# A change to a kernel

A Trainium2 kernel in Tile for eight cores. Each change is traced through the code before it is run; then its result is given, and at the end why.

## The inputs

From the reference program:

~~~python
D_MODEL = 1024
BATCH = 1
SEQ = 1024
DEPTH = 1
N_HEADS_DIFF = 8
HEAD_DIM_DIFF = 64
V_DIM_DIFF = 2 * HEAD_DIM_DIFF
Q_BLOCK = 128
N_HEADS_GLA = 4
KEY_DIM_GLA = D_MODEL // 2 // N_HEADS_GLA
VAL_DIM_GLA = D_MODEL // N_HEADS_GLA
GLA_RANK = 16
GLA_TAU = 16.0
GLA_CHUNK = 64
N_GROUPS = 4
EXPERTS_PER_GROUP = 8
N_EXPERTS = N_GROUPS * EXPERTS_PER_GROUP
TOP_K_IN_GROUP = 2
D_EXPERT = D_MODEL // 2
MOE_BLOCK = 128
LN_EPS = 1e-5
DEEPNORM_ALPHA = (2.0 * DEPTH) ** 0.25
DEEPNORM_BETA = (8.0 * DEPTH) ** -0.25
W_QA = N_HEADS_DIFF * 2 * HEAD_DIM_DIFF
W_KA = N_HEADS_DIFF * 2 * HEAD_DIM_DIFF
W_VA = N_HEADS_DIFF * V_DIM_DIFF
W_QB = N_HEADS_GLA * KEY_DIM_GLA
W_KB = N_HEADS_GLA * KEY_DIM_GLA
W_VB = N_HEADS_GLA * VAL_DIM_GLA
W_GB = N_HEADS_GLA * VAL_DIM_GLA
W_AB = GLA_RANK
W_GATES = 2 * D_MODEL
IN_WIDTHS = (W_QA, W_KA, W_VA, W_QB, W_KB, W_VB, W_GB, W_AB, W_GATES)
D_IN = W_QA + W_KA + W_VA + W_QB + W_KB + W_VB + W_GB + W_AB + W_GATES
~~~

The reference program's inputs, by name, type and shape, before any split over the cores:

~~~text
x: bfloat16 [1, 1024, 1024]
c: bfloat16 [1, 1024]
w_ada: bfloat16 [1, 1024, 6144]
b_ada: bfloat16 [1, 6144]
w_in: bfloat16 [1, 1024, 8208]
b_gates: bfloat16 [1, 2048]
w_alpha: bfloat16 [1, 16, 512]
b_alpha: bfloat16 [1, 512]
lambda_q1: bfloat16 [1, 64]
lambda_k1: bfloat16 [1, 64]
lambda_q2: bfloat16 [1, 64]
lambda_k2: bfloat16 [1, 64]
diff_norm_g: bfloat16 [1, 128]
gla_norm_g: bfloat16 [1, 256]
w_branch_a: bfloat16 [1, 1024, 1024]
w_branch_b: bfloat16 [1, 1024, 1024]
w_out: bfloat16 [1, 1024, 1024]
ln1_g: bfloat16 [1, 1024]
ln1_b: bfloat16 [1, 1024]
w_router_g: bfloat16 [1, 1024, 4]
b_router_g: bfloat16 [1, 4]
w_router_e: bfloat16 [1, 1024, 32]
b_router_e: bfloat16 [1, 32]
w_gate_e: bfloat16 [1, 32, 1024, 512]
w_up_e: bfloat16 [1, 32, 1024, 512]
w_down_e: bfloat16 [1, 32, 512, 1024]
ln2_g: bfloat16 [1, 1024]
ln2_b: bfloat16 [1, 1024]
~~~

## The kernel

This version passes the check below. Parts that the changes do not touch are left out, as marked.

~~~python
from contextlib import ExitStack
from concourse import bass, mybir
from concourse.libnrt import get_dma_mask_from_physical, logical_to_physical_core_id
from concourse.masks import make_identity
from concourse.kernels.custom_comms.mesh import (
    tile_mesh_allgather_device,
    tile_mesh_alltoall_device,
)
G8 = [list(range(8))]
W8 = ("core_a", "core_b", "hbm")
BF = mybir.dt.bfloat16
F16 = mybir.dt.float16
F32 = mybir.dt.float32
I32 = mybir.dt.int32
A = mybir.ActivationFunctionType
OP = mybir.AluOpType
# ... lines 17 to 19 left out
ALPHA = 2.0 ** 0.25
# ... lines 21 to 27 left out
def kernel(tc, ins, outs):
    nc = tc.nc
    V, S, P, T = nc.vector, nc.scalar, nc.gpsimd, nc.tensor
# ... lines 31 to 36 left out
    with es:
        dram = es.enter_context(tc.tile_pool(name="dram", bufs=1, space=bass.MemoryType.DRAM))
        cp = es.enter_context(tc.sbuf_pool(name="const", bufs=1))
        sp2 = es.enter_context(tc.sbuf_pool(name="small2", bufs=2))
        big = es.enter_context(tc.sbuf_pool(name="big", bufs=1))
        ps = es.enter_context(tc.psum_pool(name="ps", bufs=1))
        def B(off_kb, shape, dt, name):
            return big.tile(shape, dt, name=name, offset=int(off_kb * KB))
        def PS(bank, shape, dt, name):
            return ps.tile(shape, dt, name=name, offset=2 * KB * bank)
        mmc = [0]
        def mm(shape, dt=F32):
            mmc[0] ^= 1
            return PS(mmc[0], shape, dt, f"mm{mmc[0]}")
        x_sb = cp.tile([128, 1024], BF, name="x_sb")
        nc.sync.dma_start(out=x_sb[:], in_=ins["x"][0])
# ... lines 53 to 71 left out
        ident = cp.tile([128, 128], BF, name="ident")
        make_identity(nc, ident[:])
# ... lines 74 to 83 left out
        V.tensor_copy(out=cf[:], in_=ccol[:])
        ce = cp.tile([128, 1], F32, name="ce")
        S.activation(ce[:], cf[:], A.Tanh, scale=0.5)
        V.tensor_scalar(out=ce[:], in0=ce[:], scalar1=0.5, scalar2=0.5, op0=OP.mult, op1=OP.add)
        cond = cp.tile([128, 1], BF, name="cond")
        V.tensor_tensor(out=cond[:], in0=cf[:], in1=ce[:], op=OP.mult)
        def ln_stats(src, tag):
            st = sp2.tile([128, 2, 6], F32, name="lnst")
            for hh in range(2):
                V.bn_stats(out=st[:, hh, :], in_=src[:, 512 * hh:512 * hh + 512])
            mv = sp2.tile([128, 2], F32, name="lnmv")
            V.bn_aggr(out=mv[:], in_=st[:].rearrange("p a b -> p (a b)"))
            rs = sp2.tile([128, 1], F32, name="lnrs")
            P.tensor_scalar(out=rs[:], in0=mv[:, 1:2], scalar1=EPS, scalar2=None, op0=OP.add)
            done = P.tensor_tensor(out=rs[:], in0=rs[:], in1=neghalf[:, 0:1], op=OP.pow)
            return mv, rs, done
        mv, rs, ln1_done = ln_stats(x_sb, "ln1")
        xh = B(126.5, [128, 1024], BF, "xh")
        V.tensor_scalar(out=xh[:], in0=x_sb[:], scalar1=mv[:, 0:1], scalar2=rs[:], op0=OP.subtract, op1=OP.mult)
        ps_t = [PS(6, [128, 512], BF, "tp"), PS(1, [128, 512], BF, "mm1")]
        for k in range(8):
            T.transpose(ps_t[k // 4][:, 128 * (k % 4):128 * (k % 4) + 128], xh[:, 128 * k:128 * k + 128], ident[:])
        xhT = B(128.5, [128, 1024], BF, "xhT")
        xh_done = V.tensor_copy(out=xhT[:, 0:512], in_=ps_t[0][:])
        S.copy(xhT[:, 512:1024], ps_t[1][:])
        ps_a = PS(7, [128, 48], F32, "po")
# ... lines 110 to 113 left out
        ps_b = PS(0, [128, 48], BF, "mm0")
        T.transpose(ps_b[:], bada[:], ident[0:48, 0:48])
        V.tensor_copy(out=badT[:], in_=ps_b[:])
        ps_w = PS(0, [128, 512], F32, "mm0")
        for j in range(15):
            T.matmul(ps_w[:], lhsT=ident[:], rhs=x_sb[:, 0:512], start=True, stop=True)
        V.tensor_copy(out=adap[:, 0:16], in_=ps_a[:, 0:16])
# ... lines 121 to 141 left out
        for at, off in ((0, 2048), (128, 4096), (272, 5120)):
# ... lines 143 to 207 left out
        with tc.manual_schedule(engines={ET.Activation, ET.DVE}):
# ... lines 209 to 211 left out
            for k in range(8):
                uk = u[:, :, k, :]
                if k in (2, 6):
                    S.activation(uk, uk, A.Identity, scale=sc1p[:, k:k + 1], bias=adaT[:, k:k + 1])
# ... lines 216 to 271 left out
        live = {}
# ... lines 273 to 284 left out
        def half(hh):
            return slice(512 * hh, 512 * hh + 512)
        def mmt(bank, key, shape, dt=F32):
            live[key] = PS(bank, shape, dt, f"mm{bank}")
            return live[key]
        def chunk(w, key, hh, sl):
            p_ = mmt(sl["mm"][0], (key, hh), [128, 512])
            for k in range(8):
                T.matmul(p_[:], lhsT=w[:, k, :], rhs=u[:, 4 * hh:4 * hh + 4, k, :], start=(k == 0), stop=(k == 7))
        def qk(hh, ks):
            if ks[0] == 0:
                live["q", hh] = PS(2 + hh, [128, 512], F32, f"ckq{hh}")
                live["k", hh] = PS(4 + hh, [128, 512], F32, f"ckk{hh}")
# ... lines 298 to 303 left out
        def _(sl):
            live["ada"] = PS(7, [128, 48], F32, "po")
# ... lines 306 to 317 left out
        def _(sl):
            live["arow0"] = B(152, [128, 1024], F32, "arow0")
            spread_mm(0, sl["mm"])
# ... lines 321 to 324 left out
        def _(hh, sl):
            p_ = live.pop(("q", hh))
            for c in range(2):
                S.activation(qA[c][0:64, half(hh)], p_[64 * c:64 * c + 64, :], A.Copy, scale=0.125)
        @family("evk")
        def _(hh, sl):
            p_ = live.pop(("k", hh))
            for c in range(2):
                if hh == 1:
                    V.tensor_copy(out=kA[c][0:64, half(hh)], in_=p_[64 * c:64 * c + 64, :])
                else:
                    S.copy(kA[c][0:64, half(hh)], p_[64 * c:64 * c + 64, :])
        @family("tok")
        def _(b, sl):
            p_ = mmt(sl["mm"][0], ("tok", b), [128, 512])
# ... lines 340 to 342 left out
        def _(b, sl):
            p_ = live["tok", b]
            S.copy(Vv[:, b, :], p_[:, 0:272])
            t = sp2.tile([128, 128], F32, name="tg")
            S.activation(t[:], p_[:, 272:400], A.Tanh, scale=0.5)
# ... lines 348 to 361 left out
        def _(sl):
            S.activation(lsum[:], lsum[:], A.Exp)
        @task("sv3")
        def _(sl):
            V.tensor_tensor(out=nlam[:], in0=lsum[:, 1:2], in1=lsum[:, 0:1], op=OP.subtract)
# ... lines 367 to 371 left out
        def _(ic, sl):
            i, c = divmod(ic, 10)
            L = 128 * (i + 1)
            if c == 0:
                live["su", i] = sp2.tile([128, 2], F32, name="su")
            p_ = PS(2 + 2 * c, [128, 512 if i < 4 else 1024], F32, f"S{c}")
            nh = (L + 511) // 512
            for hh in range(nh):
                e = min(L, 512 * hh + 512)
                last = hh == nh - 1
                T.matmul(p_[:, 512 * hh:e], lhsT=qA[c][:, 128 * i:128 * i + 128], rhs=kA[c][:, 512 * hh:e], start=True, stop=not last)
                if last:
                    T.matmul(p_[:, L - 128:L], lhsT=ident[:], rhs=cmask[:], start=False, stop=True)
            live["S", ic] = p_
        @family("M")
        def _(ic, sl):
            L = 128 * (ic // 10 + 1)
            nm = sp2.tile([128, 1], F32, name=f"nm{ic % 10}")
            V.tensor_reduce(out=nm[:], in_=live["S", ic][:, 0:L], axis=AX.X, op=OP.max, negate=True)
            live["nm", ic] = nm
        @family("E")
        def _(ic, sl):
# ... lines 394 to 399 left out
            S.activation(pt[:, 0:L], live.pop(("S", ic))[:, 0:L], A.Exp, bias=live.pop(("nm", ic))[:], accum_out=live["su", i][:, c:c + 1])
            live["P", ic] = pt
        @family("BL")
        def _(i, sl):
            L = 128 * (i + 1)
            su = live["su", i]
            r = sp2.tile([128, 2], F32, name="r")
            V.reciprocal(out=r[:], in_=su[:])
            cn = sp2.tile([128, 1], F32, name="cn")
# ... lines 409 to 414 left out
        def _(i, sl):
            lim = sp2.tile([128, 2], F32, name="lim")
            P.tensor_tensor(out=lim[:], in0=big2[:], in1=live.pop(("su", i))[:, 0:1].to_broadcast([128, 2]), op=OP.mult)
            r2 = sp2.tile([128, 1], F32, name="r2")
# ... lines 419 to 421 left out
        def _(i, sl):
            pt_ = PS(6, [128, 1024], BF, "tp")
            at = live.pop(("at", i))
            for j in range(i + 1):
                T.transpose(pt_[:, 128 * j:128 * j + 128], at[:, 128 * j:128 * j + 128], ident[:])
            live["tp", i] = pt_
        @family("C")
        def _(i, sl):
# ... lines 430 to 432 left out
            S.copy(aT[:, 0:L], live.pop(("tp", i))[:, 0:L])
            live["aT", i] = aT
        @family("PV")
        def _(i, sl):
            po = PS(7, [128, 128], F32, "po")
# ... lines 438 to 442 left out
        def _(i, sl):
            lim = live.pop(("lim", i))
            oc = sp2.tile([128, 128], F32, name="oc")
# ... lines 446 to 448 left out
        def _(i, sl):
            jk = sp2.tile([128, 128], F32, name="jk")
            sq = sp2.tile([128, 4], F32, name="sq")
            S.activation(jk[:], live["oc", i][:], A.Square, scale=live["r2", i][:], accum_out=sq[:, 0:1])
# ... lines 453 to 465 left out
        def _(sl):
            p_ = mmt(sl["mm"][0], "dt", [16, 1024], BF)
            for b in range(8):
                T.transpose(p_[:, 128 * b:128 * b + 128], Vv[:, b, 256:272], ident[:])
        @task("da")
        def _(sl):
            live["abT"] = B(174.75, [16, 1024], BF, "abT")
            S.copy(live["abT"][:], live.pop("dt")[:])
        @family("dl")
        def _(hh, sl):
            q_ = mmt(sl["mm"][0], ("dl", hh), [128, 512])
            T.matmul(q_[:], lhsT=walp[:], rhs=live["abT"][:, half(hh)], start=True, stop=True)
        @family("db")
        def _(hh, sl):
            S.activation(az[:, half(hh)], live["dl", hh][:], A.Abs, bias=balf[:])
        @family("dz")
        def _(hh, sl):
            S.activation(z[:, half(hh)], live.pop(("dl", hh))[:], A.Identity, bias=balf[:])
        @task("dlog")
        def _(sl):
            S.activation(az[:], az[:], A.Exp, scale=-1.0)
            S.activation(az[:], az[:], A.Ln, bias=1.0)
        @task("ds1")
        def _(sl):
            V.scalar_tensor_tensor(out=z[:], in0=z[:], scalar=0.0, in1=az[:], op0=OP.min, op1=OP.subtract)
# ... lines 491 to 494 left out
        def _(sl):
            V.tensor_tensor(out=D[:], in0=Gc[:], in1=Gc[:, :, 31:32].to_broadcast([128, 16, 64]), op=OP.subtract)
# ... lines 497 to 500 left out
        def _(sl):
            S.activation(az[:], D[:].rearrange("p c t -> p (c t)"), A.Exp, scale=-1.0 / 16)
        @task("de2")
        def _(sl):
            S.activation(Ac[:], Gc[:, :, 63], A.Exp, scale=1.0 / 16)
            S.activation(Bc[:], D[:, :, 63], A.Exp, scale=1.0 / 16)
            S.activation(Cc[:], Gc[:, :, 31], A.Exp, scale=1.0 / 16)
        @task("de3")
        def _(sl):
            S.activation(z[:], D[:].rearrange("p c t -> p (c t)"), A.Exp, scale=1.0 / 16)
        for j, (nm_, w_) in enumerate((("ga", w_ga), ("gb", w_gb))):
            fams[nm_] = lambda hh, sl, w_=w_, nm_=nm_: chunk(w_, nm_, hh, sl)
            fams[nm_ + "e"] = lambda hh, sl, j=j, nm_=nm_: S.activation(gT[:, 4 * hh:4 * hh + 4, j, :], live.pop((nm_, hh))[:].rearrange("p (b t) -> p b t", t=128), A.Tanh, scale=0.5, bias=bgn[:, j:j + 1])
# ... lines 514 to 516 left out
        def _(hh, sl):
            V.tensor_tensor(out=kd[:, half(hh)], in0=live.pop(("kb", hh))[:], in1=az[:, half(hh)], op=OP.mult)
        @family("qbe")
        def _(hh, sl):
            V.scalar_tensor_tensor(out=qd[:, half(hh)], in0=live.pop(("qb", hh))[:], scalar=128.0 ** -0.5, in1=z[:, half(hh)], op0=OP.mult, op1=OP.mult)
        @family("gf")
        def _(q, sl):
            p_ = mmt(sl["mm"][0], ("gf", q), [128, 512], BF)
            for jj in range(4):
                b = 4 * q + jj
                T.transpose(p_[:, 128 * jj:128 * jj + 128], kd[:, 128 * b:128 * b + 128], ident[:])
        @family("gc")
        def _(q, sl):
# ... lines 530 to 534 left out
            S.copy(live["kt"][:, half(q)], live.pop(("gf", q))[:])
        @family("gk")
        def _(q, sl):
            kt = live["kt"]
            for hh in range(2):
                p_ = mmt(sl["mm"][hh], ("gk", q, hh), [128, 4, 128])
# ... lines 541 to 551 left out
        @family("st")
# ... lines 553 to 564 left out
        def _(q, sl):
            p_ = mmt(sl["mm"][0], ("gi", q), [128, 4, 128])
# ... lines 567 to 575 left out
        def _(q, sl):
            cs = live["cs"]
            p_ = mmt(sl["mm"][0], ("go", q), [128, 2, 128])
# ... lines 579 to 586 left out
        def _(q, sl):
            for jj in range(2):
                jk = sp2.tile([128, 128], F32, name="jk")
                S.activation(jk[:], live["go", q][:, jj, :], A.Square, accum_out=sssq[:, 2 * q + jj:2 * q + jj + 1])
# ... lines 591 to 594 left out
        def _(sl):
            sv_ = sssq[:].rearrange("p (b o) -> p b o", o=1)
            V.tensor_copy(out=SNDb[:, :, 128:129], in_=sv_)
            return V.tensor_tensor(out=SNDb[:, :, 129:130], in0=sv_, in1=SNDb[:, :, 128:129], op=OP.subtract)
# ... lines 599 to 610 left out
"""
        spp = {}
        def spread_mm(q, banks):
            spp[q] = []
            for half_, bank in enumerate(banks):
                p_ = PS(bank, [128, 512], F32, f"mm{bank}")
                for jj in range(4):
                    k = 8 * q + 4 * half_ + jj
                    T.matmul(p_[:, 128 * jj:128 * jj + 128], lhsT=ahi[:, k:k + 1].to_broadcast([128, 128]), rhs=ident[:], start=True, stop=False)
                    T.matmul(p_[:, 128 * jj:128 * jj + 128], lhsT=alo[:, k:k + 1].to_broadcast([128, 128]), rhs=ident[:], start=False, stop=True)
                spp[q].append(p_)
        def spread_out(q, row):
            for half_, p_ in enumerate(spp.pop(q)):
                S.copy(row[:, half(half_)], p_[:])
        def ada_take():
            V.tensor_reduce(out=adaT[:, 16:48], in_=adaR2[:].rearrange("p r j -> p j r"), axis=AX.X, op=OP.add)
            V.tensor_tensor(out=adaT[:, 16:48], in0=adaT[:, 16:48], in1=badT[:, 16:48], op=OP.add)
            V.tensor_scalar(out=adaT[:, 16:24], in0=adaT[:, 16:24], scalar1=0.5, scalar2=None, op0=OP.mult)
            V.tensor_scalar(out=adaT[:, 32:40], in0=adaT[:, 32:40], scalar1=1.0, scalar2=None, op0=OP.add)
            V.tensor_copy(out=ahi[:], in_=adaT[:, 16:48])
            V.tensor_tensor(out=alo[:], in0=adaT[:, 16:48], in1=ahi[:], op=OP.subtract)
        res_slots = {"m": "mm", "P": "P", "a": "at", "A": "aT"}
        with tc.collective(replica_groups=G8, shared_outs=[gts[:], adaR2[:], RCV[:], RCVb[:]], sems=4) as cc:
            sg_, s2, s0, s1 = cc.sems
            @task("gts")
            def _(sl):
                cc.remote_dma_broadcast_einops(gts[:], gT[:].rearrange("p b j t -> p b (j t)"), remote_sem=sg_, rearrange="R P S F -> S P R F")
                cc.remote_dma_broadcast_einops(adaR2[:], adap[:, 16:48], remote_sem=s2, repeat="R p f -> S p R f")
            with tc.manual_schedule(engines={ET.PE, ET.Activation, ET.DVE}):
                @task("adw")
                def _(sl):
                    cc.wait_inc(s2, 16, acquire=[adaR2[:]])
                    cc.wait_inc(sg_, 16, acquire=[gts[:]])
                for entry in ORDER.split():
                    nm, _, slots = entry.partition(":")
                    sl = {}
                    for ch in slots.split("."):
                        if ch:
                            sl[res_slots[ch[0]]] = [int(x) for x in ch[1:]]
                    if nm in tasks:
                        got = tasks[nm](sl)
                    else:
                        fam = nm.rstrip("0123456789")
                        got = fams[fam](int(nm[len(fam):]), sl)
                    if nm == "gs" or fam == "FN":
                        last_dve = got
            cc.remote_dma_broadcast_einops(RCV[:], SND[:], remote_sem=s0, rearrange="R P S F -> S P R F")
            cc.remote_dma_broadcast_einops(RCVb[:], SNDb[:], remote_sem=s1, rearrange="R P S F -> S P R F")
            for t in (wu, wd):
                for g in range(4):
                    tc.keep_in_program_order(P.memset(t[0:1, g, 0, 0:1], 0.0))
            cc.wait_inc(s0, 16, acquire=[RCV[:]])
            cc.wait_inc(s1, 16, acquire=[RCVb[:]])
        rows = {}
        for j, nm in enumerate(["ln1_g", "ln1_b", "ln2_g", "ln2_b"]):
            t = B(144 + 2 * j, [128, 1024], BF, "row_" + nm)
            nc.sync.dma_start(out=t[:], in_=ins[nm][0].partition_broadcast(128))
            rows[nm] = t
        load_expert(wu, "w_up_e", 8)
        load_expert(wd, "w_down_e", 4)
        arow = [live["arow0"]] + [B(152 + 4 * q, [128, 1024], F32, f"arow{q}") for q in range(1, 4)]
        g1row, sh2row, sc2row, g2row = arow
        def spread(q, banks):
            spread_mm(q, banks)
            spread_out(q, arow[q])
        ssq8 = cp.tile([128, 8], F32, name="ssq8")
        rs4 = cp.tile([128, 4], F32, name="rs4")
        diag = B(182, [128, 4, 128], BF, "diag")
        oaT = B(174, [128, 8, 128], BF, "oaT")
        obT = B(176, [128, 8, 128], BF, "obT")
        mixT = B(172, [128, 8, 128], BF, "mixT")
        ta = [B(168 + 2 * q, [128, 4, 128], F32, f"ta{q}") for q in range(2)]
        tb = [B(178 + 2 * q, [128, 4, 128], F32, f"tb{q}") for q in range(2)]
        pab = {}
        cut = 768
        lo_, hi_ = slice(0, cut), slice(cut, 1024)
        def branch(q, j, w, src):
            p_ = PS(2 + 2 * q + j, [128, 4, 128], F32, f"br{q}{j}")
            for jj in range(4):
                n = 4 * q + jj
                for k in range(8):
                    T.matmul(p_[:, jj, :], lhsT=w[:, k, 128 * n:128 * n + 128], rhs=src[:, k, :], start=(k == 0), stop=(k == 7))
            pab[q, j] = p_
        def stats(src, done):
            st = sp2.tile([128, 2, 6], F32, name="lnst")
# ... lines 696 to 701 stand in the diff
            P.tensor_scalar(out=rs[:, 0:1], in0=mv[:, 1:2], scalar1=EPS, scalar2=None, op0=OP.add)
            P.tensor_tensor(out=rs[:, 0:1], in0=rs[:, 0:1], in1=neghalf[:, 0:1], op=OP.pow)
            P.tensor_scalar(out=rs[:, 1:2], in0=mv[:, 0:1], scalar1=rs[:, 0:1], scalar2=-1.0, op0=OP.mult, op1=OP.mult)
            return mv, rs
        def norm_affine(out, src, mv, rs, grow, brow, tmp, split=True):
            if not split:
                for c_ in (half(0), half(1)):
                    V.scalar_tensor_tensor(out=tmp[:, c_], in0=src[:, c_], scalar=mv[:, 0:1], in1=grow[:, c_], op0=OP.subtract, op1=OP.mult)
                    V.scalar_tensor_tensor(out=out[:, c_], in0=tmp[:, c_], scalar=rs[:, 0:1], in1=brow[:, c_], op0=OP.mult, op1=OP.add)
                return
            S.activation(tmp[:, hi_], src[:, hi_], A.Identity, scale=rs[:, 0:1], bias=rs[:, 1:2])
            P.tensor_tensor(out=tmp[:, hi_], in0=tmp[:, hi_], in1=grow[:, hi_], op=OP.mult)
            P.tensor_tensor(out=out[:, hi_], in0=tmp[:, hi_], in1=brow[:, hi_], op=OP.add)
            for c_ in (half(0), slice(512, cut)):
                V.scalar_tensor_tensor(out=tmp[:, c_], in0=src[:, c_], scalar=mv[:, 0:1], in1=grow[:, c_], op0=OP.subtract, op1=OP.mult)
                V.scalar_tensor_tensor(out=out[:, c_], in0=tmp[:, c_], scalar=rs[:, 0:1], in1=brow[:, c_], op0=OP.mult, op1=OP.add)
        with tc.manual_schedule(engines={ET.PE, ET.Activation, ET.DVE}):
            for hf in range(2):
                p_ = PS(6 + hf, [128, 512], BF, f"oat{hf}")
                for jj in range(4):
                    T.transpose(p_[:, 128 * jj:128 * jj + 128], RCV[:, 4 * hf + jj, 0:128], ident[:])
                o_ = oaT[:, 4 * hf:4 * hf + 4, :].rearrange("p k t -> p (k t)")
                if hf == 0:
                    S.copy(o_, p_[:])
                else:
                    V.tensor_copy(out=o_, in_=p_[:])
            branch(0, 0, wba, oaT)
            branch(1, 0, wba, oaT)
            V.tensor_tensor(out=ssq8[:], in0=RCVb[:, :, 128], in1=RCVb[:, :, 129], op=OP.add)
            V.tensor_reduce(out=rs4[:], in_=ssq8[:].rearrange("p (h two) -> p h two", two=2), axis=AX.X, op=OP.add)
            P.tensor_scalar(out=rs4[:], in0=rs4[:], scalar1=1.0 / 256, scalar2=EPS, op0=OP.mult, op1=OP.add)
            rs4_done = P.tensor_tensor(out=rs4[:], in0=rs4[:], in1=neghalf[:], op=OP.pow)
            for h in range(4):
                V.tensor_scalar(out=diag[:, h, :], in0=ident[:], scalar1=rs4[:, h:h + 1], scalar2=None, op0=OP.mult)
            for hf in range(2):
                p_ = PS(6 + hf, [128, 512], F32, f"obt{hf}")
                for jj in range(4):
                    k = 4 * hf + jj
                    T.matmul(p_[:, 128 * jj:128 * jj + 128], lhsT=RCVb[:, k, 0:128], rhs=diag[:, k // 2, :], start=True, stop=True)
                o_ = obT[:, 4 * hf:4 * hf + 4, :].rearrange("p k t -> p (k t)")
                if hf == 0:
                    S.copy(o_, p_[:])
                else:
                    V.tensor_copy(out=o_, in_=p_[:])
            for q in range(2):
                V.scalar_tensor_tensor(out=ta[q][:], in0=gts[:, 4 * q:4 * q + 4, 0:128], scalar=1.0, in1=pab[q, 0][:], op0=OP.add, op1=OP.mult)
            spread(1, (0, 1))
            branch(0, 1, wbb, obT)
            branch(1, 1, wbb, obT)
            for q in range(2):
                V.scalar_tensor_tensor(out=tb[q][:], in0=gts[:, 4 * q:4 * q + 4, 128:256], scalar=1.0, in1=pab[q, 1][:], op0=OP.add, op1=OP.mult)
                V.tensor_tensor(out=mixT[:, 4 * q:4 * q + 4, :], in0=ta[q][:], in1=tb[q][:], op=OP.add)
            spread(2, (6, 7))
            py = [PS(hh, [128, 512], F32, f"mm{hh}") for hh in range(2)]
            for kk, hh in ((0, 0), (0, 1), (4, 0), (4, 1)):
                for k in range(kk, kk + 4):
                    T.matmul(py[hh][:], lhsT=mixT[:, k, :], rhs=wo[:, k, half(hh)], start=(k == 0), stop=(k == 7))
            spread(3, (4, 5))
            h1 = B(178, [128, 1024], F32, "h1")
            def h1_half(hh):
                V.tensor_tensor(out=h1[:, half(hh)], in0=py[hh][:], in1=g1row[:, half(hh)], op=OP.mult)
                V.scalar_tensor_tensor(out=h1[:, half(hh)], in0=x_sb[:, half(hh)], scalar=ALPHA, in1=h1[:, half(hh)], op0=OP.mult, op1=OP.add)
            mv, rs = stats(h1, h1_half)
            x1 = B(168, [128, 1024], F32, "x1")
            norm_affine(x1, h1, mv, rs, rows["ln1_g"], rows["ln1_b"], h1)
            mv, rs = stats(x1, lambda hh: None)
            u2 = B(174, [128, 1024], BF, "u2")
            norm_affine(u2, x1, mv, rs, sc2row, sh2row, h1)
        Wt = cp.tile([128, 8, 4], F32, name="Wt")
        Wt2 = cp.tile([128, 8, 4], F32, name="Wt2")
        Wd = cp.tile([128, 8, 4], F32, name="Wd")
        lg = cp.tile([128, 36], F32, name="lg")
        ngm = cp.tile([128, 1], F32, name="ngm")
        eg = cp.tile([128, 4], F32, name="eg")
        gw = cp.tile([128, 1], F32, name="gw")
        pen = cp.tile([128, 4], F32, name="pen")
        elm = cp.tile([128, 4, 8], F32, name="elm")
        m8 = cp.tile([128, 8], F32, name="m8")
        w12 = cp.tile([128, 4], F32, name="w12")
        u2T = B(172, [128, 8, 128], BF, "u2T")
        tbl = cp.tile([1, 1], F32, name="tbl")
        with tc.collective(replica_groups=G8, shared_outs=[u_all[:, :], Wd[:]], sems=3) as cc:
            s0, s1, s2 = cc.sems
            n0 = cc.remote_dma_broadcast_einops(u_all[:, 0:512], u2[:, 0:512], remote_sem=s0, repeat="R p f -> S (R p) f")
            with tc.manual_schedule(engines={ET.PE, ET.Activation, ET.DVE}):
                for hf in range(2):
                    p_ = PS(6 + hf, [128, 512], BF, f"u2t{hf}")
                    for jj in range(4):
                        k = 4 * hf + jj
                        T.transpose(p_[:, 128 * jj:128 * jj + 128], u2[:, 128 * k:128 * k + 128], ident[:])
                    o_ = u2T[:, 4 * hf:4 * hf + 4, :].rearrange("p k t -> p (k t)")
                    if hf == 0:
                        S.copy(o_, p_[:])
                    else:
                        V.tensor_copy(out=o_, in_=p_[:])
                pl = PS(2, [128, 36], F32, "pl")
# ... lines 798 to 801 left out
                S.activation(eg[:], lg[:, 0:4], A.Exp, bias=ngm[:], accum_out=gw[:])
# ... lines 803 to 806 left out
                V.tensor_tensor(out=w12[:, 2:3], in0=m8[:, 1:2], in1=m8[:, 0:1], op=OP.subtract)
                S.activation(w12[:, 2:3], w12[:, 2:3], A.Exp)
                S.activation(tbl[:], neghalf[0:1, 0:1], A.Silu)
# ... lines 810 to 821 left out
        E_MAX = 3
# ... lines 823 to 834 left out
            ke = cp.tile([128, E_MAX], F32, name="ke")
            P.iota(ke[:], pattern=[[256, E_MAX]], base=-768, channel_multiplier=0, **iota)
            kx = cp.tile([128, 4, 3], F32, name="kx")
            P.iota(kx[:], pattern=[[0, 4], [256, 3]], base=256, channel_multiplier=0, **iota)
            k1 = cp.tile([1, 4], F32, name="k1")
            P.memset(k1[:], 1024.0)
            P.memset(k1[:, 0:1], 0.0)
            one5 = cp.tile([128, 5], F32, name="one5")
            P.memset(one5[:], 1.0)
            vals = cp.tile([128, 8, 4], BF, name="vals")
            P.iota(vals[:, :, 0:1], pattern=[[0, 8], [0, 1]], base=0, channel_multiplier=1, **iota)
            P.iota(vals[:, :, 1:2], pattern=[[128, 8], [0, 1]], base=2048, channel_multiplier=0, **iota)
            nxz = cp.tile([128, 5], F32, name="nxz")
            P.memset(nxz[:], 0.0)
            czz = cp.tile([128, 5], F32, name="czz")
            P.memset(czz[:], 0.0)
        c4 = czz[:, 1:5]
        xg = [B(32 + 2 * j, [128, 1024], BF, f"xg{j}") for j in range(8)]
        xgx = [B(178 + 2 * j, [128, 1024], BF, f"xgx{j}") for j in range(2)]
        xTg = [B(48 + 4 * j, [128, 8, 256], BF, f"xTg{j}") for j in range(2)]
        hT = [B(56 + 2 * j, [128, 4, 256], BF, f"hT{j}") for j in range(2)]
        sgt = [B(60 + j, [128, 2, 256], BF, f"sgt{j}") for j in range(2)]
        yr = [B(62 + 2 * j, [128, 1024], BF, f"yr{j}") for j in range(8)]
        with tc.issue_after(rs4_done.ins):
            for t in xg:
                P.memset(t[:], 0.0)
        pgu = [PS(j, [128, 2, 256], F32, f"pgu{j}") for j in range(4)]
        M = cp.tile([128, 8, 4], BF, name="M")
        wtk = cp.tile([128, 8, 1], F32, name="wtk")
        pcnt = PS(7, [128, 128], F32, "pcnt")
        Mf = M[:].rearrange("p b g -> p (b g)")
        pos = cp.tile([128, 8, 4], F32, name="pos")
        posb = cp.tile([128, 8], F32, name="posb")
        pin = cp.tile([128, 8], F32, name="pin")
        pii = cp.tile([128, 8], I32, name="pii")
        pti = cp.tile([128, 8], F32, name="pti")
        OHp = B(174, [128, 8, 128], BF, "OHp")
        OHi = cp.tile([128, 8, 8], BF, name="OHi")
        Vt = cp.tile([128, 8, 8, 4], BF, name="Vt")
        sidx = cp.tile([128, 8 + 2 * E_MAX], I32, name="sidx")
        wsl = cp.tile([128, 8 + 2 * E_MAX], F32, name="wsl")
        gx = cp.tile([128, 4, 3], F32, name="gx")
        xs = cp.tile([128, 5], F32, name="xs")
        gex = cp.tile([128, E_MAX, 4], F32, name="gex")
        prx = cp.tile([128, E_MAX, 4], F32, name="prx")
        wvx = cp.tile([128, 4], F32, name="wvx")
        fs = cp.tile([128, E_MAX], F32, name="fs")
        fsj = cp.tile([128, 2 * E_MAX], F32, name="fsj")
        dcx = cp.tile([1, 4], F32, name="dcx")
        nex = cp.tile([1, E_MAX], F32, name="nex")
        act = cp.tile([1, 4, 2], F32, name="act")
        ri = cp.tile([1, 16], I32, name="ri")
        rx = cp.tile([1, 16], I32, name="rx")
        r_n, r_t, r_en, r_eg, r_tot = 0, 4, 0, 4, 8
        def slots_of(first, n):
            V.tensor_tensor(out=OHi[:, :, 0:n], in0=first.rearrange("p (o i) -> p o i", o=1).to_broadcast([128, 8, n]), in1=pti[:].rearrange("p (b o) -> p b o", o=1).to_broadcast([128, 8, n]), op=OP.is_equal)
            for q in range(4):
                V.tensor_tensor(out=Vt[:, :, 0:n, q], in0=OHi[:, :, 0:n], in1=vals[:, :, q:q + 1].to_broadcast([128, 8, n]), op=OP.mult)
        def slots_mm(bank, n):
            ps_ = PS(bank, [128, 8, 4], F32, f"pslot{bank}")
            for b in range(8):
                T.matmul(ps_[:, 0:n, :], lhsT=OHp[:, b, :], rhs=Vt[:, b, 0:n], start=(b == 0), stop=(b == 7))
            return ps_
        def slots_done(ps_, lo, n):
            sv = sp2.tile([128, 8, 4], F32, name="sv")
            V.tensor_copy(out=sv[:, 0:n], in_=ps_[:, 0:n])
            V.scalar_tensor_tensor(out=sidx[:, lo:lo + n], in0=sv[:, 0:n, 1], scalar=-2048.0, in1=sv[:, 0:n, 0], op0=OP.add, op1=OP.add)
            V.tensor_tensor(out=wsl[:, lo:lo + n], in0=sv[:, 0:n, 2], in1=sv[:, 0:n, 3], op=OP.add)
        why = "counts lie in 0..1024 by construction"
        def load_pe(col, lo, hi, t=ri):
            return nc.values_load(t[0:1, col:col + 1], engines=[ET.PE], min_val=lo, max_val=hi, skip_runtime_bounds_check_because=why)
        def loads_pe(col, n, lo, hi):
            _, v = nc.values_load_multi_w_load_instructions(ri[0:1, col:col + n], engines=[ET.PE], min_val=lo, max_val=hi, skip_runtime_bounds_check_because=why)
            return v
        scat = []
        def gather(t, i):
            P.indirect_dma_start(out=t[:], out_offset=None, in_=u_all[:, :], in_offset=bass.IndirectOffsetOnAxis(ap=sidx[:, i:i + 1], axis=0), bounds_check=1023, oob_is_err=False)
        def expert_in(tiles, xt):
            for j in range(2):
                p_ = PS(4 + j, [128, 1024], BF, f"tx{j}")
# ... lines 915 to 924 stand in the diff
            return w[:, bass.ds(g, 1), k, sl_].rearrange("p o f -> p (o f)")
        def expert_up(g, n_v, xt, h_):
            rp = T.shape_register(0)
            T.move_shape([rp], [[(1, n_v)]])
            for mh in range(2):
                pg, pu = pgu[2 * mh], pgu[2 * mh + 1]
                for m2 in range(2):
                    m = 2 * mh + m2
                    for dst, w in ((pg, wg), (pu, wu)):
                        for k in range(8):
# ... lines 935 to 958 stand in the diff
                        tc.declare_no_dep(sc_i.ins, group="scatter", reason="disjoint rows")
                    tc.add_to_no_dep_group("scatter", sc_i.ins)
                    scat.append(sc_i)
        py_ = {}
        with tc.manual_schedule(engines={ET.PE, ET.Activation, ET.DVE}):
            for t in pgu:
                S.copy(t[:].rearrange("p a n -> p (a n)"), x_sb[:, 0:512])
            for t in xgx:
                V.memset(t[:], 0.0)
            V.tensor_scalar(out=M[:], in0=Wd[:], scalar1=0.0, scalar2=None, op0=OP.is_gt)
            T.matmul(pcnt[:, 0:32], lhsT=ones[0:1, :], rhs=gb8[:].rearrange("p b g -> p (b g)"), start=True, stop=False, skip_group_check=True)
            T.matmul(pcnt[:, 0:32], lhsT=tri[:], rhs=Mf, start=False, stop=False, skip_group_check=True)
            for d in range(1, 8):
                T.matmul(pcnt[:, 4 * d:32], lhsT=ones[:], rhs=Mf[:, 0:32 - 4 * d], start=False, stop=(d == 7), skip_group_check=True)
            V.tensor_reduce(out=wtk[:, :, 0], in_=Wd[:], axis=AX.X, op=OP.add)
            V.tensor_copy(out=vals[:, :, 2:3], in_=wtk[:])
            V.tensor_tensor(out=vals[:, :, 3:4], in0=wtk[:], in1=vals[:, :, 2:3], op=OP.subtract)
            V.tensor_tensor(out=pos[:], in0=pcnt[:, 0:32].rearrange("p (b g) -> p b g", g=4), in1=M[:], op=OP.mult)
            V.tensor_reduce(out=posb[:], in_=pos[:], axis=AX.X, op=OP.add)
            pc2 = PS(6, [128, 4], F32, "pc2")
            for b in range(8):
                T.matmul(pc2[:], lhsT=ones[:], rhs=Mf[:, 4 * b:4 * b + 4], start=(b == 0), stop=(b == 7))
            V.tensor_scalar(out=pii[:], in0=posb[:], scalar1=-1.0, scalar2=None, op0=OP.add)
            V.tensor_scalar(out=pii[:], in0=pii[:], scalar1=127, scalar2=None, op0=OP.bitwise_and)
            V.tensor_copy(out=pin[:], in_=pii[:])
            V.scalar_tensor_tensor(out=pti[:], in0=posb[:], scalar=-1.0, in1=pin[:], op0=OP.add, op1=OP.subtract)
            slots_of(ift[:], 8)
            for b in range(8):
                V.tensor_scalar(out=OHp[:, b, :], in0=ifr[:], scalar1=pin[:, b:b + 1], scalar2=None, op0=OP.is_equal)
            S.copy(c4, pc2[:])
            slots_done(slots_mm(4, 8), 0, 8)
            for i in range(8):
                gather(xg[i], i)
            cg = czz[0:1, 1:5]
            V.tensor_scalar(out=ri[:, r_n:r_n + 4], in0=cg, scalar1=1.0, scalar2=256.0, op0=OP.max, op1=OP.min)
            V.tensor_tensor(out=act[:], in0=jb[0:1], in1=cg.rearrange("p (g e) -> p g e", e=1).to_broadcast([1, 4, 2]), op=OP.is_lt)
            V.tensor_scalar(out=ri[:, r_t:r_t + 8], in0=act[:].rearrange("p g j -> p (g j)"), scalar1=511.0, scalar2=1.0, op0=OP.mult, op1=OP.add)
            n_v = loads_pe(r_n, 4, 1, 256)
            n_2 = loads_pe(r_t, 8, 1, 512)
            pw_ = PS(5, [128, 512], F32, "pwarm")
            for j in range(7):
                T.matmul(pw_[:], lhsT=ident[:], rhs=x_sb[:, 0:512], start=True, stop=True)
            V.tensor_tensor(out=gx[:], in0=c4.rearrange("p (g o) -> p g o", o=1).to_broadcast([128, 4, 3]), in1=kx[:], op=OP.is_gt)
            V.tensor_reduce(out=nxz[:, 1:5], in_=gx[:], axis=AX.X, op=OP.add)
            V.tensor_tensor_scan(out=xs[:], data0=one5[:], data1=nxz[:], initial=0.0, op0=OP.mult, op1=OP.add)
            V.tensor_tensor(out=gex[:], in0=ie[:], in1=xs[:, 0:4].rearrange("p (o g) -> p o g", o=1).to_broadcast([128, E_MAX, 4]), op=OP.is_ge)
            V.tensor_scalar(out=wvx[:], in0=nxz[:, 0:4], scalar1=-256.0, scalar2=1024.0, op0=OP.mult, op1=OP.add)
            V.tensor_tensor(out=prx[:], in0=gex[:], in1=wvx[:].rearrange("p (o g) -> p o g", o=1).to_broadcast([128, E_MAX, 4]), op=OP.mult)
            V.tensor_reduce(out=fs[:], in_=prx[:], axis=AX.X, op=OP.add)
# ... lines 1008 to 1013 stand in the diff
            for j in range(2):
                gather(xgx[j], 8 + j)
            V.tensor_reduce(out=nex[:], in_=gex[0:1], axis=AX.X, op=OP.add)
            V.tensor_scalar(out=rx[:, r_eg:r_eg + E_MAX], in0=nex[:], scalar1=-1.0, scalar2=None, op0=OP.add)
            V.tensor_tensor(out=dcx[:], in0=cg, in1=czz[0:1, 0:4], op=OP.subtract)
            V.tensor_tensor(out=dcx[:], in0=dcx[:], in1=k1[:], op=OP.add)
            V.tensor_tensor(out=prx[0:1], in0=gex[0:1], in1=dcx[:].rearrange("p (o g) -> p o g", o=1).to_broadcast([1, E_MAX, 4]), op=OP.mult)
            V.tensor_reduce(out=nex[:], in_=prx[0:1], axis=AX.X, op=OP.add)
            V.tensor_tensor(out=nex[:], in0=nex[:], in1=fs[0:1, :], op=OP.subtract)
            V.tensor_scalar(out=rx[:, r_en:r_en + E_MAX], in0=nex[:], scalar1=1.0, scalar2=256.0, op0=OP.max, op1=OP.min)
            V.tensor_copy(out=rx[:, r_tot:r_tot + 1], in_=xs[0:1, 4:5])
            for hh in range(2):
                py_[hh] = PS(6 + hh, [128, 512], F32, f"py{hh}")
            S.copy(py_[0][:], x_sb[:, 0:512])
# ... lines 1028 to 1036 stand in the diff
                for j in range(2):
                    gather(xgx[j], 8 + 2 * e + j)
            expert_in(xgx, xTg[0])
            g_e = load_pe(r_eg + e, 0, 3, rx)
            expert_up(g_e, load_pe(r_en + e, 1, 256, rx), xTg[0], hT[0])
            expert_down(g_e, None, hT[0], yr[2 * e:2 * e + 2], 8 + 2 * e, False)
            if e + 1 < E_MAX:
                with tc.If(units > e + 1):
                    extra(e + 1)
        with tc.If(units > 0):
            extra(0)
        yR = B(32, [128, 8, 1024], BF, "yR")
        h2 = B(178, [128, 1024], F32, "h2")
        ob = B(176, [128, 1024], BF, "ob")
        oall = B(48, [128, 8, 1024], BF, "oall")
        fence_t = cp.tile([1, 8], F32, name="fence_t")
        fence = P.memset(fence_t[:], 0.0)
        for sc_i in scat:
            tc.add_manual_dep(fence.ins, sc_i.ins.name, mybir.DependencyInfo(mybir.DependencyClass.Sync, mybir.DependencyReason.DATA), reason="all rows written")
        with tc.issue_after(fence.ins):
            with tc.collective(replica_groups=G8, shared_outs=[yR[:]], sems=2) as cc:
                sems = cc.sems
                for hh in range(2):
                    cc.remote_dma_broadcast_einops(yR[:, :, half(hh)], y_part[:, half(hh)], remote_sem=sems[hh], rearrange="R (S t) d -> S t R d")
# ... lines 1061 to 1077 stand in the diff
            dst = logical_to_physical_core_id(k.logical - arm_rank)
            return arm_rank, dst, get_dma_mask_from_physical(int(k) % 128, dst)
        def arrivals(k):
            chip = k.logical - k.logical % 8
            dst = logical_to_physical_core_id(chip)
            return sum(get_dma_mask_from_physical(logical_to_physical_core_id(chip + r), dst).bit_count() for r in range(8))
        with tc.collective(replica_groups=G8, shared_outs=[oall[:]], sems=2) as cc:
            sems = cc.sems
            for arm in tc.SwitchCoreId([ET.Pool, ET.SP], n=128):
                rank, dst, mask = route(arm)
                for hh in range(2):
                    cc.remote_dma(oall[:, rank, half(hh)], ob[:, half(hh)], remote_sem=sems[hh], pid=dst % 8, routing_id=arm.pa.rid, dma_engine_mask=mask)
                if rank == 0:
                    for hh in range(2):
                        cc.wait_inc(sems[hh], arrivals(arm), acquire=[oall[:, :, half(hh)]])
                    for hh in range(2):
                        nc.sync.dma_start(out=ov[:, :, half(hh)], in_=oall[:, :, half(hh)])
~~~

## The check

Each version is built for the chip and then run in the instruction-level simulator with its race detector on. The run must end, and the outputs must be finite and agree with the reference within bounds. A version can fail by a data race, a semaphore race, a deadlock, NaN or inf, wrong values, a read of memory that it has not written, or a refusal by the build. The simulator fills memory that was never written with NaN and refuses most reads of bytes that still belong to an earlier tile. Tile gives a tile its slot at its first write; tiles of one tag take their slots in the order in which the code first writes them, while other ready work may be reordered; a deadlock over slots is found when the kernel is built.

## Change 1, to the kernel above

~~~diff
--- before.py
+++ after.py
@@ -696,6 +696,8 @@
             for hh in range(2):
                 done(hh)
                 V.bn_stats(out=st[:, hh, :], in_=src[:, half(hh)])
+            return moments(st)
+        def moments(st):
             mv = sp2.tile([128, 2], F32, name="lnmv")
             V.bn_aggr(out=mv[:], in_=st[:].rearrange("p a b -> p (a b)"))
             rs = sp2.tile([128, 2], F32, name="lnrs2")
@@ -915,10 +917,7 @@
                 for k in range(8):
                     T.transpose(p_[:, 128 * k:128 * k + 128], tiles[j][:, 128 * k:128 * k + 128], ident[:])
                 pv = p_[:].rearrange("p (k t) -> p k t", k=8)
-                if j == 0:
-                    S.copy(xt[:, :, 0:128], pv)
-                else:
-                    V.tensor_copy(out=xt[:, :, 128:256], in_=pv)
+                S.copy(xt[:, :, 128 * j:128 * j + 128], pv)
         def wcol(w, g, k, sl_):
             if isinstance(g, int):
                 return w[:, g, k, sl_]
@@ -935,24 +934,23 @@
                             T.matmul(dst[:, m2, :].shape_from_register(rp), lhsT=wcol(w, g, k, slice(128 * m, 128 * m + 128)), rhs=xt[:, k, :].shape_from_register(rp), start=(k == 0), stop=(k == 7))
                 S.activation(sgt[mh][:], pg[:], A.Silu)
                 V.tensor_tensor(out=h_[:, 2 * mh:2 * mh + 2, :], in0=sgt[mh][:], in1=pu[:], op=OP.mult)
-        def expert_down(g, n2s, h_, tiles, i0, free):
-            for j in range(2):
+        def expert_down(g, n2s, h_, tiles, i0, free, last=False):
+            for j in (1, 0) if last else (0, 1):
                 i = i0 + j
                 if n2s:
                     rp = T.shape_register(1 + j)
                     T.move_shape([rp], [[(1, n2s[j])]])
                 yt = tiles[j]
                 for hh in range(2):
-                    p_ = py_[hh]
+                    p_ = py_[hh] if not last or j else PS(4 + hh, [128, 512], F32, f"pz{hh}")
+                    if last and j == 0:
+                        V.tensor_copy(out=p_[:], in_=x_sb[:, 0:512]) if hh else S.copy(p_[:], x_sb[:, 0:512])
                     for k in range(4):
                         dst, src = p_[:], wcol(wd, g, k, half(hh))
                         if n2s:
                             dst, src = dst.shape_from_register(rp), src.shape_from_register(rp)
                         T.matmul(dst, lhsT=h_[:, k, 128 * j:128 * j + 128], rhs=src, start=(k == 0), stop=(k == 3))
-                    if hh == 0:
-                        S.activation(yt[:, half(hh)], p_[:], A.Copy, scale=wsl[:, i:i + 1])
-                    else:
-                        V.tensor_scalar(out=yt[:, half(hh)], in0=p_[:], scalar1=wsl[:, i:i + 1], scalar2=None, op0=OP.mult)
+                    V.scalar_tensor_tensor(out=yt[:, half(hh)], in0=p_[:], scalar=wsl[:, i:i + 1], in1=g2row[:, half(hh)], op0=OP.mult, op1=OP.mult)
                 sc_i = P.indirect_dma_start(out=y_part[:, :], out_offset=bass.IndirectOffsetOnAxis(ap=sidx[:, i:i + 1], axis=0), in_=yt[:], in_offset=None, bounds_check=1023, oob_is_err=False)
                 if free:
                     if scat:
@@ -1008,6 +1006,8 @@
             V.tensor_tensor(out=fs[:], in0=fs[:], in1=ke[:], op=OP.add)
             V.tensor_tensor(out=fsj[:].rearrange("p (e j) -> p e j", j=2), in0=jb[:, 0:E_MAX, :], in1=fs[:].rearrange("p (e o) -> p e o", o=1).to_broadcast([128, E_MAX, 2]), op=OP.add)
             slots_of(fsj[:], 2 * E_MAX)
+            xa = [B(172 + 2 * q, [128, 1024], BF, f"xa{q}") for q in range(2)]
+            V.tensor_scalar(out=xa[0][:], in0=x1[:], scalar1=ALPHA, scalar2=None, op0=OP.mult)
             expert_in(xg[0:2], xTg[0])
             ps_x = slots_mm(6, 2 * E_MAX)
             slots_done(ps_x, 8, 2 * E_MAX)
@@ -1028,9 +1028,11 @@
             V.tensor_copy(out=py_[1][:], in_=x_sb[:, 0:512])
             for g in range(4):
                 expert_up(g, n_v[g], xTg[g % 2], hT[g % 2])
+                if g == 1:
+                    V.scalar_tensor_tensor(out=xa[1][:], in0=x1[:], scalar=ALPHA, in1=xa[0][:], op0=OP.mult, op1=OP.subtract)
                 if g + 1 < 4:
                     expert_in(xg[2 * g + 2:2 * g + 4], xTg[(g + 1) % 2])
-                expert_down(g, n_2[2 * g:2 * g + 2], hT[g % 2], yr[2 * g:2 * g + 2], 2 * g, True)
+                expert_down(g, n_2[2 * g:2 * g + 2], hT[g % 2], yr[2 * g:2 * g + 2], 2 * g, True, g == 3)
         units = nc.values_load(rx[0:1, r_tot:r_tot + 1], min_val=0, max_val=E_MAX, skip_runtime_bounds_check_because=why)
         def extra(e):
             if e:
@@ -1061,17 +1063,20 @@
                 for hh in range(2):
                     cc.wait_inc(sems[hh], 16, acquire=[yR[:, :, half(hh)]])
         with tc.manual_schedule(engines={ET.PE, ET.Activation, ET.DVE}):
-            py2 = []
+            py2 = [PS(hh, [128, 512], F32, f"mm{hh}") for hh in range(2)]
             for hh in range(2):
-                p_ = PS(hh, [128, 512], F32, f"mm{hh}")
+                for q in range(2):
+                    T.matmul(py2[hh][:], lhsT=ident[:], rhs=xa[q][:, half(hh)], start=(q == 0), stop=False)
+            st = sp2.tile([128, 2, 6], F32, name="lnst")
+            for hh in range(2):
                 for r_ in range(8):
-                    T.matmul(p_[:], lhsT=ident[:], rhs=yR[:, r_, half(hh)], start=(r_ == 0), stop=(r_ == 7))
-                py2.append(p_)
-            def h2_half(hh):
-                V.tensor_tensor(out=h2[:, half(hh)], in0=py2[hh][:], in1=g2row[:, half(hh)], op=OP.mult)
-                V.scalar_tensor_tensor(out=h2[:, half(hh)], in0=x1[:, half(hh)], scalar=ALPHA, in1=h2[:, half(hh)], op0=OP.mult, op1=OP.add)
-            mv, rs = stats(h2, h2_half)
-            norm_affine(ob, h2, mv, rs, rows["ln2_g"], rows["ln2_b"], h2, False)
+                    T.matmul(py2[hh][:], lhsT=ident[:], rhs=yR[:, r_, half(hh)], start=False, stop=(r_ == 7))
+                V.bn_stats(out=st[:, hh, :], in_=py2[hh][:])
+            mv, rs = moments(st)
+            for hh in range(2):
+                c_ = half(hh)
+                V.scalar_tensor_tensor(out=h2[:, c_], in0=py2[hh][:], scalar=mv[:, 0:1], in1=rows["ln2_g"][:, c_], op0=OP.subtract, op1=OP.mult)
+                V.scalar_tensor_tensor(out=ob[:, c_], in0=h2[:, c_], scalar=rs[:, 0:1], in1=rows["ln2_b"][:, c_], op0=OP.mult, op1=OP.add)
         ov = outs[0][0].rearrange("(r p) f -> p r f", p=128)
         def route(k):
             arm_rank = k.logical % 8
~~~

### Trace

1. Hunks in order.
 - `stats`: split, its tail becomes `moments(st)` (tags `lnmv`, `lnrs2`).
 - `expert_in`: both PSUM copies go to ScalarE (banks 4, 5 into `xTg`).
 - `expert_down`: new `last`; the order of j is reversed; new tiles `pz0`, `pz1` in banks 4, 5; evacuation is one VectorE instruction with `g2row`.
 - `xa[0]`, `xa[1]` at 172 and 174 KB; `xa[0]` is written before `expert_in(xg[0:2], ...)`.
 - Group loop: `xa[1]` is written at g == 1; `last` is `g == 3`.
 - Tail: `py2` in banks 0, 1 is seeded by `xa`, then adds `yR`; statistics and affine read PSUM.

2. `moments`. `stats` calls it by closure. The `def` stands before the first call, `stats(h1, h1_half)`, so the name is bound. The moved lines still end in `return mv, rs`. The tail allocates `lnst` with `[128, 2, 6]`, the shape of the tag; both halves are written by `bn_stats` before `bn_aggr`. With `bufs=2`, this fourth `lnst` needs the second one's readers, long past. Sound.

3. `expert_in`. j=0 fills `xt[:, :, 0:128]` and j=1 fills `xt[:, :, 128:256]`; together they are the 256 columns of `xTg`. PSUM is read as bf16, legal for ScalarE by the Trainium skill's PSUM page, and the output is SBUF. The removed VectorE copy carried the tile dependency on `tx1`, which moves to ScalarE with the instruction.

4. Does `xa` overwrite something live? `[128, 1024]` bf16 is 2048 bytes per partition, so `xa[0]` is 172–174 KB and `xa[1]` is 174–176 KB.
 - At 172: `mixT` (last read by the `py` matmuls) and `u2T`. The reads of `u2T` lie in lines left out, but before the printed `lg` work; the overlap is tracked by tile release.
 - At 174: `u2`, already displaced by `OHp`. `OHp` is read by `slots_mm(4, 8)` and again by `slots_mm(6, 2 * E_MAX)`.
 The `B` call for `xa[1]` stands before that second `slots_mm`. Does the claim come too early? The slot is taken at the first write, the `scalar_tensor_tensor` under `if g == 1`, which follows `slots_mm(6, ...)` in the code. At that write PE has an earlier, independently completable set of reads to finish, so VectorE waits and no cycle forms. `extra` uses `sidx` and `wsl`, not `OHp`.

5. Is `x1` still there, and `g2row`? `x1` is 168–172 KB. `g2row` is `arow[3]` at 152 + 12 = 164–168 KB. `xg` 32–48, `xTg` 48–56, `hT` 56–60, `sgt` 60–62, `yr` 62–78, `xgx` 178–182 miss both. `spread(3, (4, 5))` wrote `g2row` before the experts. `ob` at 176–178 and `h2` at 178–182 miss `xa`. Every byte has its writer first.

6. `expert_down`, first trips: g=0, `last` False, j = 0, 1, `p_ = py_[hh]` in every case since `not last` is true. The new evacuation has `in0=p_` in PSUM, `in1=g2row` fp32 in SBUF, a `[128, 1]` fp32 SBUF scalar, and bf16 SBUF output: one PSUM tensor input, all at partition 0. Legal. g=2 is alike.

7. Last trip, g=3: j=1 first, i=7, `shape_register(2)`, `n2s[1]`, tile `yr[7]`, banks 6, 7. Then j=0, i=6, `shape_register(1)`, `n2s[0]`, `yr[6]`, and `PS(4 + hh, ...)`. Index, weight column and tile all follow j, so the reversal alters only scatter order; the scatters carry `reason="disjoint rows"`.

8. Can `pz` contain unwritten columns? `n_2` is 1 or 512. With 1 the matmuls write one column, but `S.copy(p_[:], ...)` or `V.tensor_copy` first fills all 512 with `x_sb`, 4-byte writes. A `start` clears bits and not data, as the Trainium skill's PSUM page states, so the rest stays finite. That is the job of the `py_` seeding, repeated here.

9. Do banks 4 and 5 still belong to `tx0`, `tx1`? `expert_in` runs last in the loop at g=2 (`xg[6:8]`); at g=3 `g + 1 < 4` is false. Its transposes are read by `S.copy`, issued before `expert_up(3, ...)`. `pz0` is seeded on ScalarE and `pz1` on VectorE, each after the release of `tx`. In program order, seed, matmuls, evacuation: PE waits for the seed, VectorE for PE. VectorE's seed of `pz1` comes after the evacuation of `pz0`, needing only `pz0`'s matmuls, which precede `pz1`'s on PE. No cycle. `extra` opens new `tx` tiles there, after the `pz` readers.

10. Does `extra` meet `last`? Its call ends in `False` for `free`, so `last` stays False and `py_` is used with full 512 columns; the scale by `g2row` applies there as well. No contribution misses the gate.

11. Tail accumulation. `py2[0]`, `py2[1]` are banks 0 and 1, formerly `pgu[0]`, `pgu[1]`, whose last readers are in the experts and in `extra`; the first `xa` matmul claims them. For hh=0: q=0 `start=True`, q=1 adds, r_=0..6 add, r_=7 `stop=True`. The hh=1 start falls between, but clears only bank 1. No second start hits bank 0. `yR` is acquired by `cc.wait_inc(sems[hh], 16, ...)`; the seed matmuls need only `xa`.

12. Bank conflict? `bn_stats` on bank 0 follows that bank's r_=7 matmul, and PE then works in bank 1. The affine reads follow both. Its operands are PSUM `py2`, SBUF row `ln2_g`, and scalar `mv`; the second instruction has SBUF only, at partition 0.

13. Arithmetic. Old: ALPHA·x1 + g2·Σ y. New: Σ bf16(g2·w·y) + xa0 + xa1. `xa[1]` is ALPHA·x1 − `xa[0]`, so the pair carries about 16 bits. Rounding `yr` to bf16 after the gate has the same relative size as before it. `g2row` is equal on all cores: `adaT` sums `adaR2`, which holds every core's part. Then (h − mean)·g·rs + b is the formula `norm_affine(..., False)` used. Values hold.

14. Weighing: no fault found. The riskiest access is `xa[1]` over `OHp`, closed by its first write at `if g == 1`, after `slots_mm(6, 2 * E_MAX)`; next is `pz` in banks 4 and 5, closed by `if g + 1 < 4` and the two seeds. The forecast is a pass, with residual risk in lines left out.

Verdict before the run: it passes the check (chance of passing: 88 in 100).

### Result

The version passed the check.

## Why change 1 passed

A near version deadlocked:

~~~text
concourse.bass_interp.DeadlockException: Deadlock detected!
Tile yR_2827 (needed by I-2833, InstRemoteDMABroadcastHostgenTriggerAnt from kernel.py::1059) is waiting for a slot of tag 'offset=32768 bytes=16384 bufs=1 align_bytes=32' of pool 'big' (bufs=1); live tiles on the bytes of that tag's free slots: xg4_1708, xg5_1709, xg6_1710, xg7_1711.
Tile xa0_1903 (needed by I-1905, InstTensorScalarPtr from kernel.py::1010) is waiting for a slot of tag 'offset=174080 bytes=2048 bufs=1 align_bytes=32' of pool 'big' (bufs=1); live tiles on the bytes of that tag's free slots: x1_1591.
[cut]
~~~

From that version to this one:

~~~diff
--- before.py
+++ after.py
@@ -1007,5 +1007,5 @@
             V.tensor_tensor(out=fsj[:].rearrange("p (e j) -> p e j", j=2), in0=jb[:, 0:E_MAX, :], in1=fs[:].rearrange("p (e o) -> p e o", o=1).to_broadcast([128, E_MAX, 2]), op=OP.add)
             slots_of(fsj[:], 2 * E_MAX)
-            xa = [B(170 + 2 * q, [128, 1024], BF, f"xa{q}") for q in range(2)]
+            xa = [B(172 + 2 * q, [128, 1024], BF, f"xa{q}") for q in range(2)]
             V.tensor_scalar(out=xa[0][:], in0=x1[:], scalar1=ALPHA, scalar2=None, op0=OP.mult)
             expert_in(xg[0:2], xTg[0])
~~~

The place that could most easily have broken is where `xa` lies against `x1`, which both `xa` instructions read. The code decides it: `x1 = B(168, [128, 1024], F32, "x1")` is 4096 bytes per partition, 168 to 172 KB. `B(172 + 2 * q, ...)` puts `xa[0]` at 172 to 174 and `xa[1]` at 174 to 176, 2048 bytes each, so neither touches `x1`.

The near version's `B(170 + 2 * q, ...)` put `xa[0]` at 170 to 172 KB, the upper half of `x1`. The message names it: `xa0_1903`, needed by I-1905, waits for 'offset=174080 bytes=2048', and 174080 is 170 × 1024; the live tile there is `x1_1591`. Tile gives a slot at the first write. That write is `V.tensor_scalar(out=xa[0][:], in0=x1[:], ...)`, itself a reader of `x1`, and `xa[1]` reads `x1` again at `g == 1`. The slot therefore waits for readers that cannot run before it. The wait of `yR_2827` on `xg4` to `xg7` is likely downstream, since VectorE's manual order is stuck.

At 172 and 174 KB the earlier tenants finish independently: `u2T` before the expert code (its reads are in lines left out), and `OHp` at `slots_mm(6, 2 * E_MAX)`, ahead of the write of `xa[1]`. No run on a chip is shown.

The trace in hindsight. The forecast was right. Steps 4 and 5 decided it: step 5 places `x1` at 168–172 KB and step 4 places `xa` at 172–176 KB, so no `xa` write needs bytes that its own instruction reads. The final step ranked the `OHp` overlap as riskiest, while the near run, with `xa` placed two KB lower, broke on `x1`. Step 4 rested on left-out lines for the reads of `u2T`, and step 13 on left-out lines for `badT` being the same on every core. The pass settles, for the simulator, the doubts over `OHp`, banks 4 and 5, and gating by `g2row` before the sum.

To carry over. When a new tile is placed by a fixed offset, compute its byte range against every operand of its first writing instruction and of later ones: a first write onto bytes of a tile that the same instruction reads cannot get its slot.
